# A change to a kernel

A Trainium2 kernel in raw Bass. Each change is traced through the code before it is run; then its result is given, and at the end why.

## The inputs

From the reference program:

~~~python
D_MODEL = 1024
BATCH = 1
SEQ = 2048
DEPTH = 2
MIX_WIDTH = D_MODEL
BRANCH = MIX_WIDTH // 2
GLA_HEADS = 4
GLA_DK = BRANCH // 2 // GLA_HEADS
GLA_DV = BRANCH // GLA_HEADS
GLA_RANK = 16
GLA_TAU = 16.0
GLA_CHUNK = 64
SGU_GROUPS = 4
SGU_CHUNK = 128
SGU_CH = BRANCH // SGU_GROUPS
RET_HEADS = 4
RET_DK = BRANCH // 2 // RET_HEADS
RET_DV = BRANCH // RET_HEADS
RET_CHUNK = 128
ROPE_BASE = 10000.0
POOL_WINDOWS = (2, 4, 8, 16)
POOL_CH = BRANCH // len(POOL_WINDOWS)
DN_ALPHA = (2 * DEPTH) ** 0.25
DN_BETA = (8 * DEPTH) ** -0.25
LN_EPS = 1e-5
EVEN_SIZES = (GLA_HEADS * GLA_DK, GLA_HEADS * GLA_DK, BRANCH, BRANCH, GLA_RANK,
              BRANCH, BRANCH, BRANCH)
ODD_SIZES = (RET_HEADS * RET_DK, RET_HEADS * RET_DK, BRANCH, BRANCH,
             BRANCH, BRANCH)
DEPTH_2 = 1
H_A = 4
DK_A = 128
DV_A = 128
W_A = H_A * DV_A
CONV_W = 4
CHUNK = 64
H_B = 4
R_KV = 128
DV_B = 128
W_B = H_B * DV_B
H_IDX = 8
D_IDX = 64
TOPK_MAX = 256
Q_BLOCK = 128
N_BUCKETS = 32
def setup_inputs(seed=0):
    out = dict(first_inputs(seed))
    for name, value in second_inputs(seed + 1).items():
        if name != "x":
            out[name + "_2"] = value
    return out
def setup_inputs(seed=0):
    import zlib
    import numpy as np
    out = dict(_drawn_inputs(seed))
    spreads = {}
    factors = {'l0_w_a2': 3.321,
     'l0_b_a': 7.945,
     'l0_gla_norm_g': 3.48,
     'l0_sgu_ln_g': 8.0,
     'l0_sgu_ln_b': 8.0,
     'l0_b_s': 5.332,
     'l1_ret_norm_g': 3.554,
     'l1_pool_scale': 7.653,
     'b_ada_2': 4.463,
     'g_gdn_2': 14.971,
     'g_kv_2': 8.0,
     'rel_bias_2': 5.045,
     'g_post_2': 3.889}
    for name, (base, spread) in spreads.items():
        noise = np.random.default_rng([zlib.crc32(name.encode()), seed]).standard_normal(out[name].shape)
        drawn = base * np.exp(spread * noise) if base else spread * noise
        out[name] = __import__('jax').numpy.asarray(drawn.astype(out[name].dtype))
    for name, factor in factors.items():
        out[name] = (out[name] * factor).astype(out[name].dtype)
    return out
~~~

## The kernel

This version passes the check below. Parts that the changes do not touch are left out, as marked.

~~~python
import math
from contextlib import ExitStack
import numpy as np
import concourse.bass as bass
from concourse import mybir
F32 = mybir.dt.float32
BF16 = mybir.dt.bfloat16
I32 = mybir.dt.int32
ALU = mybir.AluOpType
ACT = mybir.ActivationFunctionType
AX = mybir.AxisListType
P = 128
SEQ, D = 2048, 1024
BLOCKS = SEQ // P
KT = D // P
# ... lines 16 to 22 left out
class Signal:
    def __init__(self, sem, per=1):
        self.sem, self.per, self.first = sem, per, 0
    def start(self):
        self.first = 1
        return self.sem
    def inc(self):
        return self.sem, 1
    def upto(self, i, k=None):
        return self.sem, i * self.per + (self.per if k is None else k) + self.first
    def before(self, i):
        assert self.first
        return self.sem, i * self.per + self.first
# ... lines 36 to 48 left out
        self.eng, self.sem, self.count = eng, sem, 0
    def inc(self):
        self.count += 1
        return self.sem, 1
    def settle(self):
        self.eng.wait_ge(self.sem, self.count)
# ... lines 55 to 59 left out
    def __init__(self, r, p, last=False):
        self.r, self.p, self.i, self.last = r, p, 2 * r + p, last
        self.q = 1 - p
class Ahead:
    def __init__(self, sem, name, W_in, weights, parts, rows=None, xb=None):
        wv = weights.rearrange("(k p) n -> p k n", p=P)
        self.W_in, self.parts, self.rows, self.xb = W_in, [[(W_in[:, :, to:to + n], wv[:, :, a:a + n]) for to, a, n in part]
                                                           for part in parts], rows, xb
# ... lines 68 to 75 left out
    def load_rows(self, eng, n):
        eng.dma_start(self.xb[:, n, :], self.rows[n * P:(n + 1) * P, :]).then_inc(self.x_in[n].sem, 16)
class Turned:
    def __init__(self, sem, hT, stored):
        self.hT, self.stored, self.h_in = hT, stored, Signal(sem("s_h_in"))
# ... lines 81 to 98 left out
def spread(ap, n):
    return ap.unsqueeze(2).broadcast_to([ap.shape[0], ap.shape[1], n])
# ... lines 101 to 105 left out
EVEN_W = 3088
EVEN_CUTS = (0, 440, 880, 1320, 1764, 2204, 2644, EVEN_W)
EVEN_ORDER = (1, 2, 3, 4, 5, 0, 6)
def even_layer(nc, x, ident_d, w_a2, b_a, gla_g, sgu_g, sgu_b, w_s, b_s, w_out, ln_g, ln_b, consts, x_next,
# ... lines 110 to 112 left out
    with ExitStack() as ctx:
        sem = ctx.enter_context(Semaphores(nc, "e_"))
        def sb(name, shape, dt=F32):
            return ctx.enter_context(nc.sbuf_tensor("e_" + name, shape, dt))
        def sig(name, per=1):
            return Signal(sem(name), per)
        W_in = own.W_in
        W_out = sb("w_out", [P, KT, D])
# ... lines 121 to 147 left out
        S = sb("S", [P, 2, P])
# ... lines 149 to 162 left out
        bank = [ctx.enter_context(nc.psum_tensor(f"e_ps{n}", [P, 512], F32)) for n in range(8)]
        zk, bTp, qkTp, scp, Up, op = bank[2], bank[3], bank[4], bank[5], bank[6], bank[7]
        Uc = Up[:, 0:256], bTp[:, 256:512]
        loaded, ident_loaded, wout_loaded = sig("loaded"), sig("ident"), sig("w_out")
        w_parts = [(EVEN_CUTS[c], EVEN_CUTS[c + 1] - EVEN_CUTS[c]) for c in EVEN_ORDER]
        x_in = own.x_in
        stored = sig("stored")
        setup = sig("setup")
        ws_turned, ws_ready = sig("ws_turned"), sig("ws_ready")
        xT_made, xT_ready = sig("xT_made", 2), sig("xT_ready", 2)
        proj_made, proj_ready = sig("proj_made", 7), sig("proj_ready", 7)
# ... lines 174 to 176 left out
        qkT_made, qkd_ready, kst_ready = sig("qkT_made"), sig("qkd_ready"), sig("kst_ready")
        sc_made, probs_ready = sig("sc_made"), sig("probs_ready")
        U_made, Smid_ready, S_ready = sig("U_made"), sig("Smid_ready"), sig("S_ready")
# ... lines 180 to 185 left out
        catT_made, catT_ready = sig("catT_made", 2), sig("catT_ready", 2)
        y_made, r_ready, lnmv_ready, lnrs_ready, lnn_ready, out_ready = (
# ... lines 188 to 338 left out
        def _(act):
            o = Order(act, orders["act"])
            act.preload_act_table_set(TABLES)
            def sigmoid(dst, src, scale, ready):
                act.activation(dst, src, ACT.Exp, scale=scale).then_inc(*o.inc())
                o.settle()
                act.activation(dst, dst, ACT.Ln, bias=1.0).then_inc(*o.inc())
                o.settle()
                act.activation(dst, dst, ACT.Exp, scale=-1.0).then_inc(*ready.inc())
# ... lines 348 to 359 left out
            def body(b):
# ... lines 361 to 386 left out
                act.wait_ge(stored.sem, 16 * i + 1)
# ... lines 388 to 404 left out
                for half in range(2):
                    act.wait_ge(*catT_made.upto(i, half + 1))
                    act.activation(catT[:, half * 512:(half + 1) * 512], (qkTp, scp)[half][:], ACT.Copy)\
                       .then_inc(*catT_ready.inc())
# ... lines 409 to 418 left out
        def _(dve):
# ... lines 420 to 425 left out
            dve.memset(st6[:], 0.0).then_inc(*setup.inc())
            dve.wait_ge(*ws_turned.upto(0))
            dve.wait_ge(loaded.sem, NSMALL)
# ... lines 429 to 431 left out
            def body(b):
# ... lines 433 to 435 left out
                dve.wait_ge(*qkT_made.upto(i))
# ... lines 437 to 462 left out
                for g in range(2):
                    dve.scalar_tensor_tensor(S[:, g, :], Smid[:, g, :], ebT[:, g, 127:128],
                                             Uc[1][:, g * P:(g + 1) * P], ALU.mult, ALU.add)\
                       .then_inc(*(S_ready if g else o).inc())
                dve.wait_ge(*sq_ready.upto(i))
                dve.tensor_reduce(ss[:], sq[:].rearrange("p (h e) -> p h e", h=4), AX.X, ALU.add).then_inc(*ss_ready.inc())
                dve.wait_ge(stored.sem, 16 * i + 1)
# ... lines 470 to 480 left out
                dve.wait_ge(*y_made.upto(i))
                for half in range(2):
                    dve.scalar_tensor_tensor(cat[:, half * 512:(half + 1) * 512], xb[:, p, half * 512:(half + 1) * 512],
                                             ALPHA, (zk, bTp)[half][:], ALU.mult, ALU.add)\
                       .then_inc(*(r_ready if half else o).inc())
                dve.wait_ge(*r_ready.upto(i))
# ... lines 487 to 496 left out
        def _(pool):
            o = Order(pool, orders["pool"])
            pool.wait_ge(loaded.sem, NSMALL)
            def body(b):
# ... lines 501 to 520 left out
                pool.tensor_tensor(cat[:], cat[:], ln_grow[:], ALU.mult).then_inc(*o.inc())
                o.settle()
# ... lines 523 to 537 stand in the diff
        sem = ctx.enter_context(Semaphores(nc, "o_"))
        def sb(name, shape, dt=F32):
            return ctx.enter_context(nc.sbuf_tensor("o_" + name, shape, dt))
        def sig(name, per=1):
            return Signal(sem(name), per)
        W_in, beside = own.W_in, Carve(arena, KT * ODD_W)
        W_out = sb("w_out", [P, KT, D])
        xT = sb("xT", [P, KT * P])
# ... lines 546 to 549 left out
        inv = sb("inv", [P, 32])
        dmat = beside(4, P)
        winter = beside(4, P)
        wstate = sb("wstate", [P, 4])
        gammac = sb("gammac", [P, 2])
        band = beside(12, P)
        poolw = beside(4, P)
        ret_row = sb("ret_row", [P, 512])
        scale_row = sb("scale_row", [P, 512])
        ln_grow = sb("ln_grow", [P, D])
        ln_brow = sb("ln_brow", [P, D])
        eps = sb("eps", [P, 1])
        halfpi = sb("halfpi", [P, 1])
# ... lines 563 to 571 stand in the diff
        rb = sb("rb", [P, 8, 32])
        rc = sb("rc", [P, 8, 32])
# ... lines 574 to 581 left out
        S = sb("S", [P, 2, P])
# ... lines 583 to 590 left out
        lnmv = sb("lnmv", [P, 2])
        lnrs = sb("lnrs", [P, 1])
# ... lines 593 to 598 stand in the diff
        xT_made, xT_ready = sig("xT_made", 2), sig("xT_ready", 2)
        proj_made, proj_ready = sig("proj_made", 5), sig("proj_ready", 5)
        rot_ready, qkT_made, qk_ready, kst_ready = sig("rot"), sig("qkT_made"), sig("qk_ready"), sig("kst")
        rot_part = sig("rot_part")
        sc_made, probs_ready, U_made, o_made, S_ready = sig("sc_made"), sig("probs"), sig("U_made"), sig("o_made"), sig("S_ready")
# ... lines 604 to 606 left out
        catT_made, catT_ready = sig("catT_made", 2), sig("catT_ready", 2)
        y_made, r_ready, lnmv_ready, lnrs_ready, lnn_ready, out_ready = (
            sig("y_made"), sig("r_ready"), sig("lnmv"), sig("lnrs"), sig("lnn"), sig("out_ready"))
        orders = {n: sem("order_" + n) for n in ("act", "dve", "pool")}
# ... lines 611 to 623 stand in the diff
                sp.sem_inc(s, 1)
            sp.dma_start(posi[:], positions.rearrange("(b p) -> b p", p=P)).then_inc(pos_loaded.sem, 16)
            sp.dma_start(inv[:], inv_d).then_inc(pos_loaded.sem, 16)
# ... lines 627 to 651 stand in the diff
                pe.wait_ge(x_in[p].sem, 16 * r + 16)
                pe.wait_ge(*proj_ready.before(i))
                for half in range(2):
                    for k in range(4):
                        t = 4 * half + k
                        m = pe.transpose(bank[half][:, k * P:(k + 1) * P], xb[:, p, t * P:(t + 1) * P], ident[:])
                    m.then_inc(*xT_made.inc())
            def project(i, p, c):
# ... lines 660 to 662 left out
                else:
                    pe.wait_ge(*proj_ready.upto(i, c - 1))
                for k in range(KT):
                    m = pe.matmul(bank[c % 2][:], xT[:, k * P:(k + 1) * P], W_in[:, k, off:off + 512],
                                  start=(k == 0), stop=(k == KT - 1))
                m.then_inc(*proj_made.inc())
            turn_x(0, 0, 0)
            pe.wait_ge(*own.weights(0))
            project(0, 0, 0)
            pe.wait_ge(*posr_ready.upto(0))
            pe.transpose(y0[:, 0:BLOCKS], posr[:], ident[0:BLOCKS, 0:BLOCKS]).then_inc(*pos_turned.inc())
            for c in range(1, 4):
                pe.wait_ge(*own.weights(c))
                project(0, 0, c)
            pe.wait_ge(*own.weights(4))
            pe.wait_ge(loaded.sem, NSMALL)
            pe.wait_ge(*setup.upto(0))
            def body(b, first=False):
# ... lines 681 to 690 left out
                pe.wait_ge(*proj_ready.upto(i, 4))
                pe.wait_ge(*S_ready.before(i))
# ... lines 693 to 700 left out
                pe.wait_ge(*rot_ready.upto(i))
                pe.wait_ge(*catT_ready.before(i))
                for g in range(4):
                    m = pe.transpose(qkTp[:, g * P:(g + 1) * P], rot[:, 2 * g:2 * g + 2, :].rearrange("p a b -> p (a b)"), ident[:])
                m.then_inc(*qkT_made.inc())
# ... lines 706 to 717 left out
                pe.wait_ge(*r_ready.before(i))
# ... lines 719 to 739 left out
                for half in range(2):
                    for n, k in enumerate((4, 5, 6, 7, 0, 1, 2, 3)):
                        if half == 0 and n % 4 == 0:
                            pe.wait_ge(*catT_ready.upto(i, 1 + n // 4))
                        m = pe.matmul((y0, y1)[half][:], catT[:, k * P:(k + 1) * P],
                                      W_out[:, k, half * 512:(half + 1) * 512], start=(n == 0), stop=(n == KT - 1))
                m.then_inc(*y_made.inc())
# ... lines 747 to 754 left out
        def _(act):
# ... lines 756 to 760 left out
            def project(i, p, c):
                act.wait_ge(*proj_made.upto(i, c + 1))
                act.activation(chunks(p)[c][1], bank[c % 2][:], ACT.Copy).then_inc(*proj_ready.inc())
            def sigmoid(dst, src, scale, ready):
                act.activation(dst, src, ACT.Exp, scale=scale).then_inc(*o.inc())
                o.settle()
                act.activation(dst, dst, ACT.Ln, bias=1.0).then_inc(*o.inc())
                o.settle()
                act.activation(dst, dst, ACT.Exp, scale=-1.0).then_inc(*ready.inc())
# ... lines 770 to 773 left out
            act.activation(sin[:], red[:], ACT.Sin).then_inc(*o.inc())
            act.activation(cos[:], turns[:], ACT.Sin).then_inc(*o.inc())
            o.settle()
            act.preload_act_table_set(TABLES)
# ... lines 778 to 783 stand in the diff
                nxt = []
                if not b.last:
# ... lines 786 to 789 left out
                act.wait_ge(*y_made.before(i))
# ... lines 791 to 794 left out
                act.wait_ge(*proj_ready.upto(i))
                sigmoid(gt[:], gates[:, p, :], -1.0, gsig_ready)
# ... lines 797 to 804 left out
                for half in (1, 0):
                    act.wait_ge(*catT_made.upto(i, 2 - half))
                    act.activation(catT[:, half * 512:(half + 1) * 512], (qkTp, scp)[half][:], ACT.Copy)\
                       .then_inc(*catT_ready.inc())
# ... lines 809 to 817 left out
        def _(dve):
# ... lines 819 to 827 left out
            dve.tensor_tensor(ang[:], spread(posf[:], 32), over_heads(inv[:], BLOCKS), ALU.mult).then_inc(*o.inc())
            o.settle()
            def reduce(dst, quarter, done):
                dve.tensor_scalar(rnd, ang[:], 1 / TWO_PI, quarter, ALU.mult, ALU.add).then_inc(*o.inc())
# ... lines 832 to 834 left out
                dve.scalar_tensor_tensor(dst, rnd, -PI_A, ang[:], ALU.mult, ALU.add).then_inc(*o.inc())
# ... lines 836 to 842 left out
                dve.tensor_scalar(dst, dst, -math.pi * (1 - 1e-7), None, ALU.max).then_inc(*done.inc())
            rnd = cos[:]
# ... lines 845 to 850 stand in the diff
                i, p = b.i, b.p
                x12 = qk[:, p, :].rearrange("p (h a j) -> p h a j", h=8, a=2)
                cs, sn = (over_heads(t[:, bass.ds(i, 1), :].rearrange("p a j -> p (a j)"), 8) for t in (cos, sin))
                dve.wait_ge(*proj_ready.upto(i, 1))
                dve.wait_ge(*qkT_made.before(i))
# ... lines 856 to 860 left out
                dve.tensor_tensor(rot[:, :, 32:64], rc[:], rd[:], ALU.add).then_inc(*rot_ready.inc())
                dve.wait_ge(*qkT_made.upto(i))
# ... lines 863 to 867 left out
                dve.tensor_tensor(qw[:], qz[:], winter[:], ALU.mult).then_inc(*o.inc())
# ... lines 869 to 871 left out
                dve.wait_ge(stored.sem, 16 * i + 1)
# ... lines 873 to 882 left out
                for g in range(2):
                    dve.scalar_tensor_tensor(S[:, g, :], S[:, g, :], gammac[:, g:g + 1], Up[:, g * P:(g + 1) * P],
                                             ALU.mult, ALU.add).then_inc(*(S_ready if g else o).inc())
                dve.wait_ge(*rs_ready.upto(i))
                for h in range(4):
                    dve.tensor_scalar(cat[:, h * P:(h + 1) * P], op[:, h * P:(h + 1) * P], mv[:, h, 0:1], rs[:, h:h + 1],
# ... lines 889 to 894 stand in the diff
                                             ALPHA, (y0, y1)[half][:], ALU.mult, ALU.add)\
                       .then_inc(*(r_ready if half else o).inc())
                dve.wait_ge(*r_ready.upto(i))
# ... lines 898 to 907 left out
        def _(pool):
            o = Order(pool, orders["pool"])
            pool.wait_ge(loaded.sem, NSMALL)
            pool.wait_ge(*setup.upto(0))
            def body(b):
# ... lines 913 to 915 left out
                pool.wait_ge(*proj_ready.upto(i, 1))
                pool.wait_ge(*rot_ready.before(i))
                pool.tensor_tensor(ra[:], x12[:, :, 0, :], cs, ALU.mult).then_inc(*o.inc())
                pool.tensor_tensor(rd[:], x12[:, :, 1, :], cs, ALU.mult).then_inc(*rot_part.inc())
                pool.wait_ge(*rot_ready.upto(i))
                pool.tensor_tensor(kst[:].rearrange("p (h d) -> p h d", h=4), rot[:, 4:8, :], spread(wstate[:], 64), ALU.mult)\
# ... lines 922 to 933 left out
            over_blocks(pool, body)
LEVELS = (1, 2, 4, 8, 16, 32)
# ... lines 936 to 942 stand in the diff
    with ExitStack() as ctx:
        sem = ctx.enter_context(Semaphores(nc, "d_"))
        def sb(name, shape, dt=F32):
            return ctx.enter_context(nc.sbuf_tensor("d_" + name, shape, dt))
# ... lines 947 to 956 stand in the diff
        xss = sb("xss", [P, 1])
        xrs = sb("xrs", [P, 1])
# ... lines 959 to 999 left out
        X = sb("X", [P, 4, DC])
# ... lines 1001 to 1004 left out
        S = sb("S", [P, 4, P])
# ... lines 1006 to 1009 left out
        oa = sb("oa", [P, 512])
        osq = sb("osq", [P, 4, P])
        ones = sb("ones", [P, P])
        pre_row, post_row = (t[:].rearrange("p n t -> p (n t)")[:, 0:D] for t in (sg, cT))
# ... lines 1014 to 1021 stand in the diff
        xss_ready, hs_ready, h_ready = sig("xss"), sig("hs"), sig("h_ready")
        hT_made, hT_ready = sig("hT_made", 2), sig("hT_ready", 2)
        proj_made, proj_ready = sig("proj_made", 5), sig("proj_ready", 5)
        halo_ready, conv_ready, cexp_ready, cln_ready, csig_ready, act_ready = sig("halo"), sig("conv"), sig("cexp"), sig("cln"), sig("csig"), sig("silu")
# ... lines 1026 to 1028 left out
        D_ready, dec_ready, eG_ready = sig("D", 2), sig("dec", 2), sig("eG")
        qkn_ready, kg_ready, vb_ready = sig("qkn"), sig("kg"), sig("vb")
        qkT_made, qT_ready, kT_ready, qg_ready = sig("qkT_made"), sig("qT"), sig("kT"), sig("qg")
        kk_made, L_ready, attn_ready = sig("kk_made"), sig("L"), sig("attn")
        T_ready, T_turned, R_ready = sig("T"), sig("T_turned"), sig("R")
        Lm_ready, X_made, X_ready, RX_made, join_ready = sig("Lm", 5), sig("X_made", 5), sig("X", 5), sig("RX_made", 5), sig("join", 5)
        wu_made, wT_ready, u_ready = sig("wu_made"), sig("wT", 2), sig("u")
        wS_made, vnew_ready, U_made, S_ready = sig("wS_made", 2), sig("vnew", 2), sig("U_made", 2), sig("S", 2)
        o_made, so_ready, ro_ready, gz_ready, oa_ready = sig("o_made"), sig("so"), sig("ro"), sig("gz"), sig("oa")
        zsig_ready, osq_ready, sp_ready = sig("zsig"), sig("osq"), sig("sp")
        orders = {n: sem("order_" + n) for n in ("act", "dve", "pool")}
        started = [s.start() for s in (proj_ready, oa_ready, hT_made, h_stored, oa_stored)]
# ... lines 1041 to 1049 left out
        small = [(seg[:], seg_d), (big[:], big_d),
                 (lev[:], lev_d), (eal[:], row(a_log)), (dtb[:], row(dt_bias)), (gdn_row[:], row(g_gdn)),
                 (shift_row[:], row(b_ada[0:D])), (scale_row[:], row(b_ada[D:2 * D])), (gate_row[:], row(b_ada[2 * D:3 * D])),
                 (pre_row, row(g_pre)), (post_row, row(g_post))] + [
                 (convw[:, j, :], conv_w[j].rearrange("(k p) -> p k", p=P)) for j in range(4)]
        NSMALL = 16 * len(small)
        @block.sync
# ... lines 1057 to 1073 stand in the diff
                if i < 2:
                    sp.wait_ge(*hT_ready.upto(i))
                    sp.dma_start(hT_out[i], hT[:]).then_inc(h_stored.sem, 16)
            def body(b):
                if b.i == BLOCKS - 2:
# ... lines 1079 to 1081 left out
                    ahead.load_weights(sp)
                if not b.last2:
                    sp.wait_ge(*hT_ready.upto(b.i + 2))
                    sp.dma_start(hT_out[b.i + 2], hT[:]).then_inc(h_stored.sem, 16)
                if not b.last5:
                    sp.wait_ge(*hs_ready.upto(b.i + 3))
                    sp.dma_start(xb[:, b.q, :], x[bass.ds(b.i * P + 5 * P, P), :]).then_inc(x_in[b.q].sem, 16)
                sp.wait_ge(*oa_ready.upto(b.i))
                sp.dma_start(oa_out[bass.ds(b.i * P, P), :], oa[:]).then_inc(oa_stored.sem, 16)
            over_pipeline(sp, body)
            sp.wait_ge(oa_stored.sem, 16 * BLOCKS + 1)
            sp.wait_ge(h_stored.sem, 16 * BLOCKS + 1)
# ... lines 1094 to 1105 stand in the diff
                for half in range(2):
                    for k in range(4):
                        t = 4 * half + k
                        m = pe.transpose(bank[half][:, k * P:(k + 1) * P], hb[:, t * P:(t + 1) * P], ident[:])
                    m.then_inc(*hT_made.inc())
            def project(i, n):
                c, t = (n // 4, n % 4) if n < 12 else (3 + (n - 12) // 2, n % 2)
                if t == 0:
                    if c < 2:
                        pe.wait_ge(*hT_ready.upto(i))
                    else:
                        pe.wait_ge(*proj_ready.upto(i, c - 1))
                if c < 3:
                    for k in range(KT):
                        m = pe.matmul(bank[c % 2][:, t * P:(t + 1) * P], W_in[:, k, (4 * c + t) * P:(4 * c + t + 1) * P],
                                      hT[:, k * P:(k + 1) * P], start=(k == 0), stop=(k == KT - 1))
# ... lines 1122 to 1133 left out
            def decay_columns(i):
                pe.wait_ge(*gU_ready.upto(i))
                pe.matmul(bank[6][:], ones[:], gU[:].rearrange("p h t -> p (h t)"), start=True, stop=True).then_inc(*G_made.inc())
# ... lines 1137 to 1150 left out
            def turn_normalised(i):
# ... lines 1152 to 1154 left out
                m.then_inc(*qkT_made.inc())
# ... lines 1156 to 1163 left out
            pe.wait_ge(*mod_ready.upto(0, 1))
            turn_h(0)
            for n in range(16):
                if n % 4 == 0:
                    pe.wait_ge(*own.weights(n // 4))
                project(0, n)
            pe.wait_ge(*setup.upto(0))
# ... lines 1171 to 1176 left out
            def body(b):
# ... lines 1178 to 1224 left out
                pe.wait_ge(*oa_ready.before(i))
                for n in range(2):
                    a = 64 * n
                    if n:
                        pe.wait_ge(*S_ready.upto(i, 1))
# ... lines 1230 to 1256 left out
        def _(act):
            o = Order(act, orders["act"])
            act.preload_act_table_set(TABLES)
            def sigmoid(dst, src, done):
                act.activation(dst, src, ACT.Exp, scale=-1.0).then_inc(*o.inc())
                o.settle()
# ... lines 1263 to 1270 stand in the diff
            def norm_x(p):
                act.activation(hb[:], xb[:, p, :], ACT.Square, accum_out=xss[:]).then_inc(*o.inc())
                o.settle()
                act.activation(xrs[:], xss[:], ACT.Ln, bias=eps[:, 0:1], scale=1.0 / D).then_inc(*o.inc())
                o.settle()
                act.activation(xrs[:], xrs[:], ACT.Exp, scale=-0.5).then_inc(*xss_ready.inc())
            def turn_h(i):
                act.wait_ge(h_stored.sem, 16 * i + 1)
                for half in range(2):
                    act.wait_ge(*hT_made.upto(i, half + 1))
                    act.activation(hT[:, half * 512:(half + 1) * 512], bank[half][:], ACT.Copy).then_inc(*hT_ready.inc())
            def project(i, p, c):
                act.wait_ge(*proj_made.upto(i, c + 1))
                if c < 3:
                    act.activation(cv[:, p, 4 * c:4 * c + 4, 3:P + 3], by_head[c % 2], ACT.Copy).then_inc(*proj_ready.inc())
                else:
                    act.activation(zba[:, p, (c - 3) * ZH:(c - 2) * ZH], bank[c % 2][:, 0:ZH], ACT.Copy).then_inc(*proj_ready.inc())
            def softplus(i, p):
                act.wait_ge(*proj_ready.upto(i))
# ... lines 1290 to 1315 left out
            def silu_step(i, n):
# ... lines 1317 to 1322 left out
                else:
                    act.wait_ge(*cln_ready.upto(i))
                    act.activation(sg[:], sg[:], ACT.Exp, scale=-1.0).then_inc(*csig_ready.inc())
# ... lines 1326 to 1335 left out
            def copy_qT(i):
                act.wait_ge(*qkT_made.upto(i))
# ... lines 1338 to 1365 left out
            def body(b):
# ... lines 1367 to 1373 left out
                for s in range(5):
                    act.wait_ge(*X_made.upto(i, s + 1))
                    act.activation(X[:], by_chunk[2], ACT.Copy).then_inc(*X_ready.inc())
# ... lines 1377 to 1419 left out
            over_pipeline(act, body)
        @block.vector
# ... lines 1422 to 1436 stand in the diff
                                      bank[2 * which + half][:], ALU.add).then_inc(*(done if half else o).inc())
            add_row(1, scale_row, o)
            add_row(0, shift_row, mod_ready)
            dve.wait_ge(*mod_ready.upto(0, 1))
            dve.scalar_tensor_tensor(scale_row[:], scale_row[:], 1.0, pre_row, ALU.add, ALU.mult).then_inc(*mod_ready.inc())
            dve.wait_ge(*mod_ready.upto(0, 2))
            def make_h(i, p):
                dve.wait_ge(*hT_made.before(i))
                dve.wait_ge(*xss_ready.upto(i))
                dve.scalar_tensor_tensor(hb[:], xb[:, p, :], xrs[:, 0:1], scale_row[:], ALU.mult, ALU.mult)\
                   .then_inc(*hs_ready.inc())
            def add_dt_bias(i, p, last=False):
                dve.wait_ge(*proj_ready.upto(i))
# ... lines 1450 to 1476 left out
            def silu(i):
                dve.wait_ge(*csig_ready.upto(i))
                dve.tensor_tensor(cT[:], cT[:], sg[:], ALU.mult).then_inc(*act_ready.inc())
            def weigh_v(i):
                dve.wait_ge(*v_made.upto(i))
                dve.tensor_tensor(vb[:], by_head[4], spread(beta[:], P), ALU.mult).then_inc(*vb_ready.inc())
            def sums_qk(i):
                dve.wait_ge(*sq_ready.upto(i))
                dve.tensor_reduce(ss[:], sg[:, 0:8, :], AX.X, ALU.add).then_inc(*ss_ready.inc())
            def normalise_qk(i):
                dve.wait_ge(*rs_ready.upto(i))
                dve.tensor_scalar_mul(rs[:, 0:4], rs[:, 0:4], float(P) ** -0.5).then_inc(*o.inc())
                dve.tensor_tensor(kn[:], by_head[6], spread(rs[:, 4:8], P), ALU.mult).then_inc(*o.inc())
                o.settle()
                dve.tensor_tensor(qn[:], by_head[4], spread(rs[:, 0:4], P), ALU.mult).then_inc(*qkn_ready.inc())
            def copy_kT(i):
                dve.wait_ge(*qkT_made.upto(i))
# ... lines 1494 to 1504 left out
            dve.tensor_tensor(gate_row[:], gate_row[:], post_row, ALU.mult).then_inc(*mod_ready.inc())
            dve.wait_ge(*mod_ready.upto(0))
            dve.wait_ge(*eal_ready.upto(0))
            dve.tensor_scalar_mul(eal[:], eal[:], -1.0).then_inc(*setup.inc())
# ... lines 1509 to 1517 left out
            def body(b):
# ... lines 1519 to 1543 left out
                for n in range(2):
# ... lines 1545 to 1550 left out
                    for h in range(4):
                        dve.scalar_tensor_tensor(S[:, h, :], S[:, h, :], egc[:, p, 4 + 4 * n + h:5 + 4 * n + h],
                                                 by_head[3][:, h, :], ALU.mult, ALU.add)\
                           .then_inc(*(S_ready if h == 3 else o).inc())
                    dve.wait_ge(*S_ready.upto(i, n + 1))
                dve.wait_ge(*osq_ready.upto(i))
                dve.tensor_reduce(so[:], osq[:], AX.X, ALU.add).then_inc(*so_ready.inc())
# ... lines 1558 to 1620 left out
SPARSE_W = 1800
# ... lines 1622 to 1641 left out
        self.sem, self.counts, self.first = sem, counts, 0
    def upto(self, i, k=None):
        return self.sem, sum(self.counts[:i]) + (self.counts[i] if k is None else k)
def sparse_layer(nc, x, g_kv, w_uv, rel_bias, w_out, consts, gate_row, hT_in, oa_in, bias_scratch, out,
                 own, arena, rows, ident, hT, h_first):
    flip_d, late_d, onehot_d, iota_d, halves_d = consts
    with ExitStack() as ctx:
        sem = ctx.enter_context(Semaphores(nc, "s_"))
        def sb(name, shape, dt=F32):
            return ctx.enter_context(nc.sbuf_tensor("s_" + name, shape, dt))
        def sig(name, per=1):
            return Signal(sem(name), per)
        W_in, beside = own.W_in, Carve(arena, KT * SPARSE_W)
# ... lines 1655 to 1663 left out
        cat, xb = rows[:, 0, :], rows[:, 1, :]
# ... lines 1665 to 1681 left out
        ones = sb("ones", [P, 1])
# ... lines 1683 to 1712 left out
        bank = [ctx.enter_context(nc.psum_tensor(f"s_ps{n}", [P, 512], F32)) for n in range(8)]
# ... lines 1714 to 1717 left out
        loaded, loaded2, wout_loaded = sig("loaded"), sig("loaded2"), sig("w_out")
        h_in, x_in, oa_in_s, stored = h_first.h_in, sig("x_in"), sig("oa_in"), sig("stored")
        rb_ready, vec_made, vec_ready, vec_stored, bias_made, bias_ready = (
            sig("rb"), sig("vec_made"), sig("vec"), sig("vec_stored"), sig("bias_made", 2), sig("bias", 2))
        proj_made, proj_ready = sig("proj_made", 4), sig("proj_ready", 4)
# ... lines 1723 to 1732 left out
        catT_made, catT_ready, y_made, mss_ready, mrs_ready, mix_ready, out_ready = (
# ... lines 1734 to 2033 left out
        def _(dve):
# ... lines 2035 to 2140 left out
            for i in range(BLOCKS):
                W, n_pieces, j = (i + 1) * P, pieces[i], i + 1
                searched = FIRST_TOPK <= j < BLOCKS
                for h in range(4):
# ... lines 2145 to 2155 left out
                    dve.tensor_reduce(mx[:, h:h + 1], lg, AX.X, ALU.max, negate=True).then_inc(*mx_ready.inc())
# ... lines 2157 to 2180 left out
                if j < BLOCKS:
                    dve.tensor_copy(lo[:], ones[:]).then_inc(*selb_ready.inc())
# ... lines 2183 to 2206 left out
        def _(pool):
# ... lines 2208 to 2214 left out
            for i in range(BLOCKS):
# ... lines 2216 to 2220 left out
                pool.tensor_tensor(xb[:], xb[:], cat[:], ALU.add).then_inc(*out_ready.inc())
def shape_constants():
# ... lines 2223 to 2229 left out
    inv = (np.float32(10000.0) ** (-np.arange(half, dtype=np.float32) / np.float32(half))).astype(np.float32)
# ... lines 2231 to 2240 left out
    band = np.zeros((P, 12, P))
    for w_, win in enumerate(POOL_WINDOWS):
# ... lines 2243 to 2245 left out
        band[:, 8 + w_] = ((d >= 0) & (d < win)) / np.minimum(j + 1, win)[None, :] - np.eye(P)
    c["c_band"] = f(band)
# ... lines 2248 to 2259 left out
    bucket = np.where(dist < 16, dist, np.minimum(big, N_BUCKETS - 1))
    c["c_onehot"] = f((np.arange(N_BUCKETS)[:, None] == bucket[None, :]) & (dist >= 0)[None, :])
# ... lines 2262 to 2268 stand in the diff
        return [t[n + "_2"][0] for n in names.split()]
    def const(names):
        return tuple(t["c_" + n] for n in names.split())
    def even_part(c):
        lo, hi = EVEN_CUTS[c:c + 2]
        places = ((0, 1024, 0), (1024, 1040, 512), (1040, 2064, 512), (2064, 2576, -1040), (2576, EVEN_W, 0))
        return [(max(lo, a), max(lo, a) + off, min(hi, b) - max(lo, a)) for a, b, off in places if max(lo, a) < min(hi, b)]
    with ExitStack() as ctx:
        sem = ctx.enter_context(Semaphores(nc, "g_"))
        def sb(name, shape):
            return ctx.enter_context(nc.sbuf_tensor(name, shape, F32))
        arena = sb("arena", [P, KT * EVEN_W])
        xb = sb("xb", [P, 2, D])
        ident = sb("ident", [P, P])
        def weights(n):
            return arena[:, 0:KT * n].rearrange("p (k n) -> p k n", k=KT)
        rows = t["x"].rearrange("a s d -> (a s) d")
        w_last = t["w_in_2"][0]
        even = Ahead(sem, "e", weights(EVEN_W), t["l0_w_in"], [even_part(c) for c in EVEN_ORDER], rows, xb)
        odd = Ahead(sem, "o", weights(ODD_W), t["l1_w_in"], [[(a, a, 512)] for a in (0, 512, 1536, 1024, 2048)], x1, xb)
        delta = Ahead(sem, "d", weights(DELTA_W), w_last,
                      [[(0, 0, 512)], [(512, 512, 512)], [(1024, 1024, 512)], [(QKV, QKV, DELTA_W - QKV)]], x2, xb)
# ... lines 2291 to 2303 stand in the diff
                     out.rearrange("a s d -> (a s) d"), sparse, arena, xb, ident, turned, h_first)
def kernel(**inputs):
# ... lines 2306 to 2311 left out
    for name, a in list(inputs.items()) + list(shape_constants().items()):
        arrays[name] = _np.ascontiguousarray(a)
        t[name] = nc.dram_tensor(name, list(arrays[name].shape), _mybir.dt.from_np(arrays[name].dtype),
                                 kind="ExternalInput").ap()
    out = nc.dram_tensor("out", [1, SEQ, D], F32, kind="ExternalOutput").ap()
    x1 = nc.dram_tensor("x1", [SEQ, D], F32).ap()
    x2 = nc.dram_tensor("x2", [SEQ, D], F32).ap()
# ... lines 2319 to 2324 stand in the diff
~~~

## The check

Each version is built for the chip and then run in the instruction-level simulator with its race detector on. The run must end, and the outputs must be finite and agree with the reference within bounds. A version can fail by a data race, a semaphore race, a deadlock, NaN or inf, wrong values, a read of memory that it has not written, or a refusal by the build. The simulator fills memory that was never written with NaN and refuses most reads of bytes that still belong to an earlier tile.

## Change 1, to the kernel above

~~~diff
--- before.py
+++ after.py
@@ -523,15 +523,15 @@
                 pool.tensor_tensor(cat[:], cat[:], ln_brow[:], ALU.add).then_inc(*out_ready.inc())
                 o.end_block()
             over_blocks(pool, body)
-ODD_W = 2560
+ODD_W, ADA_N = 2560, 3 * D // BLOCKS
 POOL_WINDOWS = (2, 4, 8, 16)
 TWO_PI = 2 * math.pi
 PI_A = 6.28125
 PI_B = float(np.float32(TWO_PI - PI_A) // np.float32(2 ** -20) * np.float32(2 ** -20))
 PI_C = TWO_PI - PI_A - PI_B
 ROUND = 1.5 * 2 ** 23
-def odd_layer(nc, x, positions, ret_g, w_pool, pool_scale, w_out, ln_g, ln_b, consts, x_next, own, arena, xb,
-              ident, ahead):
+def odd_layer(nc, x, positions, c, w_ada, ret_g, w_pool, pool_scale, w_out, ln_g, ln_b, consts, x_next, own, arena, xb,
+              ident, ahead, mod_parts):
     inv_d, dmat_d, winter_d, wstate_d, gammac_d, band_d = consts
     O_QK, O_V, O_GC, O_P, O_GD = 0, 512, 1024, 1536, 2048
     with ExitStack() as ctx:
@@ -563,9 +563,12 @@
         posi = sb("posi", [BLOCKS, P], I32)
         posr = sb("posr", [BLOCKS, P])
         posf = sb("posf", [P, BLOCKS])
-        ang = sb("ang", [P, BLOCKS, 32])
-        red = sb("red", [P, BLOCKS, 32])
-        turns = sb("turns", [P, BLOCKS, 32])
+        scratch = sb("scratch", [P, KT * ADA_N])
+        ang, red, turns = (scratch[:, 512 * n:512 * n + 512].rearrange("p (b j) -> p b j", b=BLOCKS) for n in range(3))
+        ada = scratch[:].rearrange("p (k n) -> p k n", k=KT)
+        ada_sum = sb("ada_sum", [P, ADA_N])
+        ccol = sb("ccol", [P, KT])
+        csig = sb("csig", [P, KT])
         sin = beside(BLOCKS, 32)
         cos = beside(BLOCKS, 32)
         ra = sb("ra", [P, 8, 32])
@@ -593,6 +596,8 @@
         bank = [ctx.enter_context(nc.psum_tensor(f"o_ps{n}", [P, 512], F32)) for n in range(8)]
         y0, y1, qkTp, scp, Up, op = bank[2], bank[3], bank[4], bank[5], bank[6], bank[7]
         loaded, pos_loaded, wout_loaded = sig("loaded"), sig("positions"), sig("w_out")
+        ada_in, ada_made, ada_stored, c_loaded, csig_ready, c_ready = (
+            sig("ada_in"), sig("ada_made"), sig("ada_stored"), sig("c_loaded"), sig("csig"), sig("c_ready"))
         posr_ready, pos_turned = sig("posr"), sig("pos_turned")
         x_in = own.x_in
         stored, setup, tables = sig("stored"), sig("setup"), sig("tables", 2)
@@ -611,13 +616,14 @@
         def chunks(p):
             return [(O_QK, qk[:, p, :]), (O_V, v[:, p, :]), (O_P, pp[:, p, :]), (O_GC, gates[:, p, 0:512]),
                     (O_GD, gates[:, p, 512:1024])]
-        started = [s.start() for s in (proj_ready, S_ready, catT_ready, r_ready, y_made, qkT_made, rot_ready, stored)]
+        started = [s.start() for s in (proj_ready, S_ready, catT_ready, r_ready, y_made, qkT_made, rot_ready, stored, ada_made, ada_stored)]
         block = ctx.enter_context(nc.Block())
         small = [(dmat[:], dmat_d), (winter[:], winter_d), (wstate[:], wstate_d),
                  (gammac[:], gammac_d), (band[:], band_d), (poolw[:], w_pool.rearrange("g c d -> c g d")),
                  (ret_row[:], row(ret_g.rearrange("h e -> (h e)"))), (scale_row[:], row(pool_scale)),
                  (ln_grow[:], row(ln_g)), (ln_brow[:], row(ln_b))]
         NSMALL = 16 * len(small)
+        ada_v = w_ada.rearrange("(k p) n -> p k n", p=P)
         @block.sync
         def _(sp):
             for s in started:
@@ -627,25 +633,32 @@
             with nc.allow_non_contiguous_dma(reason="small tables"):
                 for dst, src in small:
                     sp.dma_start(dst, src).then_inc(loaded.sem, 16)
+                sp.dma_start(ccol[:], c.rearrange("(k p) -> p k", p=P)).then_inc(c_loaded.sem, 16)
             sp.dma_start(W_out[:], w_out.rearrange("(k p) n -> p k n", p=P)).then_inc(wout_loaded.sem, 16)
+            sp.wait_ge(*setup.upto(0))
             def body(b, load=True):
+                sp.wait_ge(*ada_made.before(b.i))
+                sp.dma_start(ada, ada_v[:, :, bass.ds(b.i * ADA_N, ADA_N)]).then_inc(ada_in.sem, 16)
                 if load:
                     sp.wait_ge(*r_ready.upto(b.i))
                     sp.dma_start(xb[:, b.p, :], x[bass.ds(b.i * P + 2 * P, P), :]).then_inc(x_in[b.p].sem, 16)
+                else:
+                    sp.wait_ge(*r_ready.upto(b.i))
+                    ahead.load_rows(sp, b.p)
+                sp.wait_ge(*ada_made.upto(b.i))
+                sp.dma_start(mod_parts[:, bass.ds(b.i * ADA_N, ADA_N)], ada_sum[:]).then_inc(ada_stored.sem, 16)
                 sp.wait_ge(*out_ready.upto(b.i))
                 sp.dma_start(x_next[bass.ds(b.i * P, P), :], cat[:]).then_inc(stored.sem, 16)
             with sp.Fori(0, BLOCKS // 2 - 1) as r:
                 body(Blk(r, 0))
                 body(Blk(r, 1))
+            sp.wait_ge(stored.sem, 16 * (BLOCKS - 2) + 1)
             body(Blk(BLOCKS // 2 - 1, 0), load=False)
-            sp.wait_ge(stored.sem, 16 * (BLOCKS - 1) + 1)
-            ahead.load_rows(sp, 0)
             sp.wait_ge(*proj_made.upto(BLOCKS - 1))
             ahead.load_weights(sp)
-            sp.wait_ge(*r_ready.upto(BLOCKS - 1))
-            ahead.load_rows(sp, 1)
             body(Blk(BLOCKS // 2 - 1, 1), load=False)
             sp.wait_ge(stored.sem, 16 * BLOCKS + 1)
+            sp.wait_ge(ada_stored.sem, 16 * BLOCKS + 1)
         @block.tensor
         def _(pe):
             def turn_x(i, r, p):
@@ -778,6 +791,8 @@
             act.activation(lnrs[:], eps[:], ACT.Copy).then_inc(*setup.inc())
             project(0, 0, 2)
             project(0, 0, 3)
+            act.wait_ge(c_loaded.sem, 16)
+            sigmoid(csig[:], ccol[:], -1.0, csig_ready)
             o.end_block()
             def body(b):
                 i, p = b.i, b.p
@@ -845,6 +860,9 @@
             reduce(red[:], 0.0, tables)
             reduce(turns[:], 0.25, tables)
             o.end_block()
+            dve.wait_ge(*csig_ready.upto(0))
+            dve.tensor_tensor(ccol[:], csig[:], ccol[:], ALU.mult).then_inc(*c_ready.inc())
+            dve.wait_ge(*c_ready.upto(0))
             dve.wait_ge(*setup.upto(0))
             dve.wait_ge(loaded.sem, NSMALL)
             def body(b):
@@ -889,6 +907,11 @@
                                       ALU.subtract, ALU.mult).then_inc(*o.inc())
                 o.settle()
                 dve.tensor_tensor(cat[:, 0:512], cat[:, 0:512], gates[:, p, 0:512], ALU.mult).then_inc(*oc_ready.inc())
+                dve.wait_ge(ada_in.sem, 16 * i + 16)
+                dve.tensor_tensor(ada, ada, spread(ccol[:], ADA_N), ALU.mult).then_inc(*o.inc())
+                o.settle()
+                dve.wait_ge(ada_stored.sem, 16 * i + 1)
+                dve.tensor_reduce(ada_sum[:], ada.rearrange("p k n -> p n k"), AX.X, ALU.add).then_inc(*ada_made.inc())
                 dve.wait_ge(*y_made.upto(i))
                 for half in range(2):
                     dve.scalar_tensor_tensor(cat[:, half * 512:(half + 1) * 512], xb[:, p, half * 512:(half + 1) * 512],
@@ -936,7 +959,7 @@
 DC = 64
 QKV, DELTA_W = 1536, 2056
 ZH = 260
-def delta_layer(nc, x, c, w_ada, b_ada, g_pre, conv_w, a_log, dt_bias, g_gdn, g_post, consts, gate_row,
+def delta_layer(nc, x, mod_parts, b_ada, g_pre, conv_w, a_log, dt_bias, g_gdn, g_post, consts, gate_row,
                 hT_out, oa_out, own, arena, xb, ident, hT, ahead, h_first):
     seg_d, big_d, lev_d = consts
     WA = DELTA_W
@@ -947,10 +970,7 @@
         def sig(name, per=1):
             return Signal(sem(name), per)
         W_in, beside = own.W_in, Carve(arena, KT * WA)
-        ada = beside(2, 3 * D)
-        ccol = sb("ccol", [P, KT])
-        ctmp = sb("ctmp", [P, KT])
-        cB = sb("cB", [P, KT, P])
+        mod = beside(3 * D)
         scale_row = sb("scale_row", [P, D])
         shift_row = sb("shift_row", [P, D])
         hb = sb("hb", [P, D])
@@ -1014,8 +1034,8 @@
         bank = [ctx.enter_context(nc.psum_tensor(f"d_ps{n}", [P, 512], F32)) for n in range(8)]
         by_head = [b[:].rearrange("p (h t) -> p h t", h=4) for b in bank]
         by_chunk = [b[:, 0:4 * DC].rearrange("p (h t) -> p h t", h=4) for b in bank]
-        loaded, c_loaded, aloaded = sig("loaded"), sig("c_loaded"), [sig("ada0"), sig("ada1")]
-        c_ready, ada_used, mod_made, mod_ready = sig("c_ready", 3), sig("ada_used"), sig("mod_made"), sig("mod_ready", 3)
+        loaded, mod_loaded = sig("loaded"), sig("mod_loaded")
+        ones_ready, mod_made, mod_ready = sig("ones"), sig("mod_made"), sig("mod_ready", 3)
         x_in = own.x_in
         h_stored, oa_stored, setup = sig("h_stored"), sig("oa_stored"), sig("setup")
         eps_ready, eal_ready = sig("eps"), sig("eal")
@@ -1057,17 +1077,10 @@
         def _(sp):
             for s in started:
                 sp.sem_inc(s, 1)
-            def load_ada(k):
-                sp.dma_start(ada[:, k % 2, :], w_ada[k * P:(k + 1) * P, :]).then_inc(aloaded[k % 2].sem, 16)
             with nc.allow_non_contiguous_dma(reason="small tables"):
-                sp.dma_start(ccol[:], c.rearrange("(k p) -> p k", p=P)).then_inc(c_loaded.sem, 16)
-                load_ada(0)
-                load_ada(1)
+                sp.dma_start(mod, mod_parts).then_inc(mod_loaded.sem, 16)
                 for dst, src in small:
                     sp.dma_start(dst, src).then_inc(loaded.sem, 16)
-            for k in range(2, KT):
-                sp.wait_ge(ada_used.sem, k - 1)
-                load_ada(k)
             for i in range(3):
                 sp.wait_ge(*hs_ready.upto(i))
                 sp.dma_start(xb[:, i % 2, :], x[(i + 2) * P:(i + 3) * P, :]).then_inc(x_in[i % 2].sem, 16)
@@ -1094,12 +1107,10 @@
         @block.tensor
         def _(pe):
             tiles = [(h, a) for h in range(4) for a in (0, DC)]
-            pe.wait_ge(*c_ready.upto(0))
-            for k in range(KT):
-                pe.wait_ge(aloaded[k % 2].sem, 16 * (k // 2) + 16)
-                for n in range(6):
-                    m = pe.matmul(bank[n][:], cB[:, k, :], ada[:, k % 2, n * 512:(n + 1) * 512], start=(k == 0), stop=(k == KT - 1))
-                m.then_inc(*ada_used.inc())
+            pe.wait_ge(*ones_ready.upto(0))
+            pe.wait_ge(mod_loaded.sem, 16)
+            for n in (2, 3, 0, 1, 4, 5):
+                pe.matmul(bank[n][:], ones[:], mod[:, n * 512:(n + 1) * 512], start=True, stop=True).then_inc(*mod_made.inc())
             def turn_h(i):
                 pe.wait_ge(*h_ready.upto(i))
                 pe.wait_ge(*proj_ready.before(i))
@@ -1263,8 +1274,6 @@
                 act.activation(dst, dst, ACT.Ln, bias=1.0).then_inc(*o.inc())
                 o.settle()
                 act.activation(dst, dst, ACT.Exp, scale=-1.0).then_inc(*done.inc())
-            act.wait_ge(c_loaded.sem, 16)
-            sigmoid(ctmp[:], ccol[:], c_ready)
             act.wait_ge(loaded.sem, NSMALL)
             act.activation(eal[:], eal[:], ACT.Exp).then_inc(*eal_ready.inc())
             act.wait_ge(*eps_ready.upto(0))
@@ -1422,15 +1431,11 @@
         def _(dve):
             o = Order(dve, orders["dve"])
             dve.memset(eps[:], RMS_EPS).then_inc(*eps_ready.inc())
-            dve.wait_ge(*c_ready.upto(0, 1))
-            dve.tensor_tensor(ctmp[:], ctmp[:], ccol[:], ALU.mult).then_inc(*c_ready.inc())
-            dve.wait_ge(*c_ready.upto(0, 2))
-            dve.tensor_copy(cB[:], spread(ctmp[:], P)).then_inc(*c_ready.inc())
+            dve.memset(ones[:], 1.0).then_inc(*ones_ready.inc())
             dve.memset(S[:], 0.0).then_inc(*o.inc())
-            dve.memset(ones[:], 1.0).then_inc(*o.inc())
             dve.memset(cv[:, 0, :, 0:3], 0.0).then_inc(*o.inc())
             dve.wait_ge(loaded.sem, NSMALL)
-            dve.wait_ge(ada_used.sem, KT)
+            dve.wait_ge(*mod_made.upto(0, 6))
             def add_row(which, dst, done):
                 for half in range(2):
                     dve.tensor_tensor(dst[:, half * 512:(half + 1) * 512], dst[:, half * 512:(half + 1) * 512],
@@ -2262,7 +2267,7 @@
     c["c_iota"] = f(np.tile(np.arange(1, 9), (P, 1)))
     c["c_halves"] = f(np.tile(0.5 ** np.arange(1, ROUNDS + 2), (P, 1)))
     return c
-def build(nc, t, out, x1, x2, hT, oa, bias_scratch):
+def build(nc, t, out, x1, x2, hT, oa, bias_scratch, mod_parts):
     def layer(prefix, names):
         return [t[prefix + n] for n in names.split()]
     def last(names):
@@ -2291,13 +2296,13 @@
         sparse = Ahead(sem, "s", weights(SPARSE_W), w_last, SPARSE_PARTS)
         even_layer(nc, rows, t["c_ident"], *layer("l0_", "w_a2 b_a gla_norm_g sgu_ln_g sgu_ln_b w_s b_s w_out ln_g ln_b"),
                    const("chunk causal tril"), x1, even, xb, ident, odd)
-        odd_layer(nc, x1, t["positions"].rearrange("a s -> (a s)"),
+        odd_layer(nc, x1, t["positions"].rearrange("a s -> (a s)"), *last("c w_ada"),
                   *layer("l1_", "ret_norm_g w_pool pool_scale w_out ln_g ln_b"),
-                  const("inv dmat winter wstate gammac band"), x2, odd, arena, xb, ident, delta)
+                  const("inv dmat winter wstate gammac band"), x2, odd, arena, xb, ident, delta, mod_parts)
         gate_row = sb("gate_row", [P, D])
         turned = sb("hT_in", [P, KT * P])
         h_first = Turned(sem, turned, hT)
-        delta_layer(nc, x2, *last("c w_ada b_ada g_pre conv_w a_log dt_bias g_gdn g_post"),
+        delta_layer(nc, x2, mod_parts, *last("b_ada g_pre conv_w a_log dt_bias g_gdn g_post"),
                     const("seg big lev"), gate_row, hT, oa, delta, arena, xb, ident, turned, sparse, h_first)
         sparse_layer(nc, x2, *last("g_kv w_uv"), t["rel_bias_2"], *last("w_out"),
                      const("flip late onehot iota halves"), gate_row, hT, oa, bias_scratch,
@@ -2319,6 +2324,7 @@
     hT = nc.dram_tensor("hT", [BLOCKS, P, D], F32).ap()
     oa = nc.dram_tensor("oa", [SEQ, D // 2], F32).ap()
     bias_scratch = nc.dram_tensor("bias_scratch", [4, 384], F32).ap()
-    build(nc, t, out, x1, x2, hT, oa, bias_scratch)
+    mod_parts = nc.dram_tensor("mod_parts", [P, 3 * D], F32).ap()
+    build(nc, t, out, x1, x2, hT, oa, bias_scratch, mod_parts)
     r = _run(nc, [arrays], core_ids=[0])
     return r.results[0]["out"]
~~~

### Trace

1. The diff, hunk by hunk.
 - Constants: `ADA_N = 3 * D // BLOCKS` = 192. `odd_layer` gains `c`, `w_ada`, `mod_parts`.
 - Odd buffers: `scratch` [P,1536] replaces `ang`, `red`, `turns`, which become views of it. `ada` is another view. New: `ada_sum` [P,192], `ccol`, `csig` [P,8].
 - Odd signals: `ada_in`, `ada_made`, `ada_stored`, `c_loaded`, `csig_ready`, `c_ready`. `ada_made` and `ada_stored` join `started`.
 - Odd sync queue: load of `c`, wait on `setup`, one `w_ada` slice per block, a store to `mod_parts`, and moved `load_rows` calls.
 - Odd ACT: sigmoid of `ccol`. Odd DVE: silu, then multiply and reduce per block.
 - Delta: `mod` replaces `ada`, `ccol`, `ctmp` and `cB`; six matmuls with `ones` into banks 0 to 5; `mod_made` counts them.
 - `build` and `kernel`: DRAM tensor `mod_parts` [P,3072] and new arguments.

2. Shapes and arithmetic. KT*192 = 1536 = 3*512, so the three views `scratch[:, 512 * n:512 * n + 512]` tile the tensor, each as 16 by 32. `ada` is [P,8,192]. The last slice ends at 15*192+192 = 3072, the width of `w_ada` and `mod_parts`. Each partition p stores sum over k of silu(c[kP+p])*w[kP+p,n]; the `ones` matmul then sums over p and leaves the total on every output row. That is the product which the removed loop with `cB` formed, in another fp32 order.

3. Does the first `ada` load overwrite `red` or `turns` while still in use? The sync queue does `sp.wait_ge(*setup.upto(0))` before block 0. ACT reads `red` and `turns` in the two Sin activations, then `o.settle()`, and only later issues the `lnrs` copy with `then_inc(*setup.inc())`. DVE's use of `ang` ends before its last `tables` increment; how ACT waits on `tables` is in left-out lines, but Sin needs those results. The wait on `setup` closes it.

4. Can that wait hang the sync queue? The position loads, small tables, `c` and `W_out` are all issued before it, and the odd weights and first two row blocks come from the even layer. ACT reaches `setup` from the position tables, without anything the sync queue issues later. No cycle appears.

5. Silu. ACT waits `c_loaded.sem, 16`, the whole of one DMA. `sigmoid(csig[:], ccol[:], -1.0, csig_ready)` fits the odd layer's four-argument form, runs after `act.preload_act_table_set(TABLES)`, and settles between its three steps. DVE waits `csig_ready.upto(0)`, multiplies into `ccol`, and waits `c_ready.upto(0)` before any later use. ACT's read of `ccol` ended two settles before `csig_ready`. The skill's warning that same-engine read-after-write needs a semaphore is met.

6. The per-block handshake on `ada`, with both started signals at 1.
 - i=0: `ada_made.before(0)` is 1; load 0 is issued. DVE waits `ada_in` 16, multiplies, settles, waits `ada_stored` 1, reduces, raising `ada_made` to 2. The sync queue waits `ada_made.upto(0)` = 2 and stores.
 - i=7: load waits 8, raised by block 6's reduce. DVE waits `ada_in` 128; then `ada_stored` 113, i.e. seven stores done. Then `ada_made` becomes 9.
 - i=15: load waits 16, DVE waits 256 and 241, `ada_made` ends at 17, and the queue finishes on `ada_stored` 257.

7. Could an early part of a later DMA meet a wait? The skill's DMA page warns that a semaphore shared by two DMAs in flight can reach the count too soon. Load i+1 waits for `ada_made` of block i, which follows DVE's wait on load i. Store i needs `ada_made(i)`, which follows the wait on store i-1. One of each is in flight at a time, so every threshold belongs to one DMA.

8. DVE operands. `spread(ccol[:], ADA_N)` gives [P,8,192], equal to `ada`. The reduce sees "p n k" = [P,192,8] and leaves [P,192] in `ada_sum`. All start at partition 0 in SBUF and are fp32. The in-place product covers identical elements. Its `o.settle()` stands before the reduce.

9. Does the changed sync body deadlock? Body i goes: `ada` load, `r_ready.upto(i)`, x load, `ada_made.upto(i)`, store, `out_ready.upto(i)`, output store. DVE reaches `ada_made(i)` before `r_ready(i)`, and its new waits need only load i and store i-1, both issued already. Load i follows `out_ready(i-1)`, whose printed chain belongs to block i-1. DVE already waits on `stored.sem, 16 * i + 1` earlier in its body, so it already needs output i-1 done. No cycle on the printed lines.

10. The tail. After the loop (i up to 13) `stored` can be at most 16*14+1 = 225, exactly `16 * (BLOCKS - 2) + 1`, so stores 0 to 13 have landed. Bodies 14 and 15 then read x2 rows of blocks 0 and 1 through `ahead.load_rows(sp, b.p)`. Each waits `r_ready.upto(i)`, which follows DVE's read of `xb[:, p]`, and `y_made` puts PE's transposes of that block earlier. `load_weights` still waits `proj_made.upto(15)`, and 8*2056 = 16448 columns end below the odd tables at 20480. This ordering is as strong as before, though earlier in time.

11. Memory in delta. `mod` takes 3072 floats from 16448, half of the removed `ada`; the odd layer's use of those columns ended with its block. The incoming sparse weights stop at 14400. `beside(3 * D)` passes one dimension; Carve is left out, so its acceptance of one is not shown. Odd growth is 832 bytes per partition plus six semaphores; the totals cannot be formed.

12. Delta inputs. `mod_parts` is written by sixteen stores which cover columns 0 to 3071 and are waited at 257 before the odd queue ends. PE waits `mod_loaded` 16 and `ones_ready`; DVE now increments the latter on the `ones` memset, which no longer adds to `o`, and `Order` counts its own calls. PE's later uses of `ones` follow that same wait.

13. Delta banks. n = 2,3,0,1,4,5, each fp32, 512 columns, one bank, `start=True`. DVE waits `mod_made.upto(0, 6)` = 6, so no row addition meets a matmul still writing; PE's `turn_h(0)` waits `mod_ready.upto(0, 1)`. Banks keep their meaning: `bank[2 * which + half]` finds scale in 2,3 and shift in 0,1. `mod_made` existed before; no printed line else increments it.

14. Removed blocks: `c_loaded`, `aloaded`, `ada_used` and delta's `c_ready` lose every printed waiter with their producers, in the sync, PE, ACT and DVE streams alike. Call arguments: `*last("c w_ada")` follows positions, `mod_parts` ends the odd call, and delta receives it after `x2`. The orders match the signatures.

15. Weighing. No fault was found. The riskiest new access is the recurring DMA into `scratch`, closed by `sp.wait_ge(*setup.upto(0))` and `ada_made.before(b.i)`. What remains is unseen: Carve with one dimension, space, and fp32 order before top-k selection. The forecast is a pass.

Verdict before the run: it passes the check (chance of passing: 87 in 100).

### Result

The version passed the check. It also gave the right result on a Trainium2 chip.

## Why change 1 passed

A near version deadlocked:

~~~text
DeadlockException: Deadlock detected!
simulate(): machine quiescent with 10 timeline(s) still parked — deadlock:
  Core 0: SP waits for DVE, DVE waits for SP.
  The program has branches, so an instruction said to be still to come may never run.
  Core 0: SP is stuck at I-1701 (DMACopy, kernel.py:77): o_r_ready (Sem168) is 16 and must be >= 17. DVE I-3072 (TensorScalarPtr, kernel.py:917) would add 1, but comes 4 instructions after I-3066, where DVE is stuck.
  Core 0: DVE is stuck at I-3066 (TensorTensor, kernel.py:911): o_ada_in (Sem131) is 240 and must be >= 256. SP I-1703 (DMACopy, kernel.py:641) would add 16, but comes 1 instruction after I-1701, where SP is stuck.
[cut]
~~~

From that version to this one:

~~~diff
--- before.py
+++ after.py
@@ -643,4 +643,7 @@
                     sp.wait_ge(*r_ready.upto(b.i))
                     sp.dma_start(xb[:, b.p, :], x[bass.ds(b.i * P + 2 * P, P), :]).then_inc(x_in[b.p].sem, 16)
+                else:
+                    sp.wait_ge(*r_ready.upto(b.i))
+                    ahead.load_rows(sp, b.p)
                 sp.wait_ge(*ada_made.upto(b.i))
                 sp.dma_start(mod_parts[:, bass.ds(b.i * ADA_N, ADA_N)], ada_sum[:]).then_inc(ada_stored.sem, 16)
@@ -650,11 +653,8 @@
                 body(Blk(r, 0))
                 body(Blk(r, 1))
+            sp.wait_ge(stored.sem, 16 * (BLOCKS - 2) + 1)
             body(Blk(BLOCKS // 2 - 1, 0), load=False)
-            sp.wait_ge(stored.sem, 16 * (BLOCKS - 1) + 1)
-            ahead.load_rows(sp, 0)
             sp.wait_ge(*proj_made.upto(BLOCKS - 1))
             ahead.load_weights(sp)
-            sp.wait_ge(*r_ready.upto(BLOCKS - 1))
-            ahead.load_rows(sp, 1)
             body(Blk(BLOCKS // 2 - 1, 1), load=False)
             sp.wait_ge(stored.sem, 16 * BLOCKS + 1)
~~~

The riskiest place is the last block. In `body(b)` the sync queue first issues the load signalled by `ada_in.sem`. Only then, under `else:`, does it run `sp.wait_ge(*r_ready.upto(b.i))` and `ahead.load_rows(sp, b.p)`. DVE needs that load before it can raise `r_ready`, because `dve.wait_ge(ada_in.sem, 16 * i + 16)` stands ahead of the `r_ready` increments.

The near version reversed this order. It ran `sp.wait_ge(*r_ready.upto(BLOCKS - 1))` and `ahead.load_rows(sp, 1)` before `body(Blk(BLOCKS // 2 - 1, 1), load=False)`. For i = 15 the row load needs 15 + 1 + 1 = 17. The message shows SP at I-1701 with `o_r_ready` 16, and the missing load, I-1703, behind it. DVE stands at I-3066 with `o_ada_in` 240, which is fifteen loads, and needs 256. Each waits for the other. The rule comes from the code's in-order streams and is confirmed by the message: a queue must issue a load before it waits for a signal that depends on that load.

The earlier row loads stay safe. `sp.wait_ge(stored.sem, 16 * (BLOCKS - 2) + 1)` waits for 225, so the stores of blocks 0 to 13 have landed; the row loads read only blocks 0 and 1.

The trace in hindsight. The forecast was right. Step 9 decided it: it lists the load before the `r_ready` wait in the body, and places `ada_made` before `r_ready` on DVE.

Step 10 is false in "This ordering is as strong as before": the old wait before row load 0 was 16 * 15 + 1 = 241, the new one is 16 * 14 + 1 = 225. It is weaker, and enough, since only blocks 0 and 1 are read. The other numbers recount correctly.

Step 9 did not trace `proj_made.upto(BLOCKS - 1)`, which stands before body 15; the pass settles that this wait ends. Steps 4, 9 and 11 rested partly on left-out lines. The run settles the doubts over one-dimension Carve, space and fp32 order for these inputs.

To carry over. When a per-block load is added to a queue, check the peeled last trips too: no wait that needs the consumer's later signal may stand ahead of the issue of that block's load.
